# A change to a kernel

A Trainium2 kernel in raw Bass. Each change is traced through the code before it is run; then its result is given, and at the end why.

## The inputs

From the reference program:

~~~python
D_MODEL = 1024
BATCH = 1
SEQ = 1024
DEPTH = 1
SSM_GROUP = 16
SSM_GROUPS = 32
SSM_WIDTH = SSM_GROUP * SSM_GROUPS
SSM_STATE = 64
HEAD_DIM = 64
HEADS_PER_GROUP = 8
ATTN_PATTERNS = ((128, 1), (512, 4), (2048, 16))
N_ATTN_GROUPS = 3
ATTN_WIDTH = HEADS_PER_GROUP * HEAD_DIM
QKV_WIDTH = N_ATTN_GROUPS * ATTN_WIDTH
QBLK = 128
IN_WIDTH = SSM_WIDTH + 3 * QKV_WIDTH + 2 * D_MODEL
SPLIT_POINTS = (SSM_WIDTH, SSM_WIDTH + QKV_WIDTH, SSM_WIDTH + 2 * QKV_WIDTH,
                SSM_WIDTH + 3 * QKV_WIDTH, SSM_WIDTH + 3 * QKV_WIDTH + D_MODEL)
N_EXPERTS = 64
TOP_K = 8
N_EXPERT_GROUPS = 8
TOPK_GROUPS = 4
EXPERT_HIDDEN = 256
SHARED_HIDDEN = 256
ROUTED_SCALE = 2.5
DISPATCH_BLK = 128
LN_EPS = 1e-5
DEEPNORM_ALPHA = (2 * DEPTH) ** 0.25
DEEPNORM_BETA = (8 * DEPTH) ** -0.25
kernel_name = "s5_dilated_attn_gated_moe_deepnorm"
~~~

The reference program's inputs, by name, type and shape:

~~~text
x: float32 [1, 1024, 1024]
w_in: float32 [1, 1024, 7168]
b_in: float32 [1, 7168]
ssm_lam_re: float32 [1, 32, 64]
ssm_lam_im: float32 [1, 32, 64]
ssm_log_dt: float32 [1, 32]
ssm_b_re: float32 [1, 32, 64, 16]
ssm_b_im: float32 [1, 32, 64, 16]
ssm_c_re: float32 [1, 32, 16, 64]
ssm_c_im: float32 [1, 32, 16, 64]
ssm_d: float32 [1, 32, 16]
w_glu: float32 [1, 512, 512]
w_br_ssm: float32 [1, 512, 1024]
w_br_attn: float32 [1, 512, 1024]
w_out: float32 [1, 1024, 1024]
ln1_g: float32 [1, 1024]
ln1_b: float32 [1, 1024]
router_w: float32 [1, 1024, 64]
router_bias: float32 [1, 64]
exp_w_gate: float32 [1, 64, 1024, 256]
exp_w_up: float32 [1, 64, 1024, 256]
exp_w_down: float32 [1, 64, 256, 1024]
sh_w_gate: float32 [1, 1024, 256]
sh_w_up: float32 [1, 1024, 256]
sh_w_down: float32 [1, 256, 1024]
ln2_g: float32 [1, 1024]
ln2_b: float32 [1, 1024]
~~~

## The kernel

This version passes the check below. Parts that the changes do not touch are left out, as marked.

~~~python
from contextlib import ExitStack
import numpy as np
import concourse.bass as bass
from concourse import mybir
F32 = mybir.dt.float32
F32R = mybir.dt.float32r
BF16 = mybir.dt.bfloat16
FP16 = mybir.dt.float16
I32 = mybir.dt.int32
ALU = mybir.AluOpType
ACT = mybir.ActivationFunctionType
AX = mybir.AxisListType
P = 128
D = 1024
L = 1024
KD = D // P
NT = L // P
SSM_W, SSM_C, SSM_G, SSM_N = 512, 16, 32, 64
# ... lines 19 to 22 left out
NG, NH, DH = 3, 8, 64
HP = NH // 2
QKV = NG * NH * DH
IN_W = SSM_W + 3 * QKV + 2 * D
C_Q, C_K, C_V, C_GS, C_GA = SSM_W, SSM_W + QKV, SSM_W + 2 * QKV, SSM_W + 3 * QKV, SSM_W + 3 * QKV + D
NB_COL = IN_W // P
ROW = DH + 2
NE, EH = 64, 256
# ... lines 31 to 39 left out
        self.eng, self.sem, self.base, self.n = eng, sem, 0, 0
# ... lines 41 to 49 left out
        self.before, self.n, self.per_turn = self.base + self.n, 0, per_turn
# ... lines 51 to 54 left out
def mm3(eng, out, lh, ll, rh, rl, first, last):
    eng.matmul(out, lh, rh, start=first, stop=False, skip_group_check=True)
    eng.matmul(out, lh, rl, start=False, stop=False, skip_group_check=True)
    return eng.matmul(out, ll, rh, start=False, stop=last, skip_group_check=True)
# ... lines 59 to 66 left out
    def sb(self, name, shape, dt=F32):
        return self.stack.enter_context(self.nc.sbuf_tensor(name, shape, dt))
    def ps(self, name, shape, dt=F32):
        return self.stack.enter_context(self.nc.psum_tensor(name, shape, dt))
    def sem(self, name):
        self.sems.append(self.nc.alloc_semaphore(name))
        return self.sems[-1]
def constants(nc, m):
# ... lines 75 to 81 left out
    def write(pool):
        ch = Chain(pool, chain_sem)
# ... lines 84 to 87 left out
        ch(pool.iota(odd, pattern=[[-1, P]], base=0, channel_multiplier=1, allow_small_or_imprecise_dtypes=True))
# ... lines 89 to 94 left out
        ch(pool.affine_select(out=ident, in_=ident, compare_op=ALU.not_equal, fill=1.0, base=0,
                              pattern=[[-1, P]], channel_multiplier=1))
        ch(pool.affine_select(out=band, in_=band, compare_op=ALU.is_ge, fill=-NEG, base=0,
                              pattern=[[1, 2 * P]], channel_multiplier=-1))
        ch(pool.affine_select(out=pair, in_=pair, compare_op=ALU.is_ge, fill=-NEG, base=0,
                              pattern=[[-1, P]], channel_multiplier=1))
        ch.sync()
        ch(pool.affine_select(out=band, in_=band, compare_op=ALU.is_ge, fill=-NEG, base=P,
                              pattern=[[-1, 2 * P]], channel_multiplier=1))
        ch.sync()
        pool.sem_inc(c["ready"], 1)
    return c, write
def s5_parameters(pool, sem, t, out):
    ch = Chain(pool, sem)
# ... lines 109 to 161 left out
    pool.sem_inc(t["den_ready"], 1)
# ... lines 163 to 188 left out
def mixer_input(nc, m, cst, io, xT_hi, xT_lo, keep, scr):
    with ExitStack() as stack:
# ... lines 191 to 200 stand in the diff
        lam_rows = a.sb("lam_rows", [PAIRS, 3, P])
        dt_rows = a.sb("dt_rows", [PAIRS, 2])
# ... lines 203 to 224 left out
        d_row = a.sb("d_row", [SSM_C, SSM_G, SSM_C])
        ps_x = a.ps("ps_x", [P, 4, 512])
# ... lines 227 to 237 stand in the diff
        staged, turned, copied_u, copied_w = a.sem("s5_staged"), a.sem("s5_turned"), a.sem("s5_ut"), a.sem("s5_wt")
        k_done, k_copied, v_done, v_copied = a.sem("s5_k"), a.sem("s5_kc"), a.sem("s5_v"), a.sem("s5_vc")
# ... lines 240 to 242 left out
        w_d = io["w_in"][0].rearrange("(q k) n -> q k n", k=KD)
        b_row = io["b_in"]
        TURNS = SSM_G // 4
        ps_ut = ps_u[:, 0].rearrange("p a (b c) -> p (a b) c", b=2)
        ps_wt = ps_u[:, 1].rearrange("p a (b c) -> p a b c", b=2)
        ps_k = ps_u[:, 2].rearrange("p a (b c) -> p (a b) c", b=2)
# ... lines 249 to 258 stand in the diff
            fr, fi = (par[n][:, :].unsqueeze(2).broadcast_to((P, PAIRS, SSM_C)) for n in ("fac_re", "fac_im"))
            pb = [prod[j][:, 0:PAIRS * SSM_C].rearrange("p (a c) -> p a c", c=SSM_C) for j in range(2)]
            for part, op in enumerate((ALU.subtract, ALU.add)):
                ch(dve.tensor_tensor(pb[0], b_raw[:, part, :, :], fr, ALU.mult))
                ch.do(dve.tensor_tensor(pb[1], b_raw[:, 1 - part, :, :], fi, ALU.mult))
                ch.do(dve.tensor_tensor(b_bar[:, part, :, :], pb[0], pb[1], op))
        def s5_outputs(dve, ch, step):
            W4 = (P, PAIRS, T + 1, SSM_C)
            pp = [prod[j][:, 0:PAIRS * (T + 1) * SSM_C].rearrange("p (a t c) -> p a t c", t=T + 1, c=SSM_C) for j in range(2)]
            cc = [c_col[:, j, :, :].unsqueeze(2).broadcast_to(W4) for j in range(2)]
            power = [par[n][:, :, :].unsqueeze(3).broadcast_to(W4) for n in ("pow_re", "pow_im")]
            part, step = divmod(step, 3)
            if step < 2:
                if (part, step) == (0, 0):
                    dve.wait_ge(p_copied, N_PAR)
                ch.do(dve.tensor_tensor(pp[step], cc[step], power[(step + part) % 2], ALU.mult))
            elif part == 0:
                ch.do(dve.tensor_tensor(c_pow[:, 0], pp[0], pp[1], ALU.subtract))
            else:
                ch.do(dve.scalar_tensor_tensor(out=c_pow[:, 1], in0=pp[0], scalar=-1.0, in1=pp[1],
                                               op0=ALU.mult, op1=ALU.subtract))
                dve.sem_inc(cpow_ready, 1)
# ... lines 281 to 295 stand in the diff
                sp.dma_start(scr["k_pad"][:, :, 0:KP0], zeros[:, :].unsqueeze(1).broadcast_to((SSM_C, SSM_G, KP0))).then_inc(stored, 16)
                sp.wait_ge(kd_ready, 1)
# ... lines 298 to 300 left out
            def _(pool):
# ... lines 302 to 308 left out
                pool.sem_inc(par_ready, 1)
# ... lines 310 to 314 left out
            def _(pe):
# ... lines 316 to 337 left out
                pe.wait_ge(ld_par, 16 * (2 + 8 + 1))
# ... lines 339 to 356 stand in the diff
                    for g in range(4):
# ... lines 358 to 379 left out
                    ins.then_inc(v_done, 1)
            @block.scalar
            def _(act):
# ... lines 383 to 386 left out
                for j, n in enumerate(("ssm_b_re", "ssm_b_im")):
                    act.dma_start(b_raw[:, j, :, :], io[n][0].rearrange("(a g) n c -> (g n) a c", g=2)).then_inc(ld_par, 16)
                for j, n in enumerate(("ssm_c_re", "ssm_c_im")):
                    for half in range(2):
                        for g in range(2):
                            act.dma_start(c_rows[:, j, half, SSM_N * g:SSM_N * g + SSM_N],
                                          io[n][0, 16 * half + g:16 * half + 16:2].rearrange("a c n -> a c n")).then_inc(ld_par, 16)
                act.dma_start(d_row[:, :, :], io["ssm_d"].rearrange("o g c -> o (g c)").broadcast_to((SSM_C, SSM_G * SSM_C))
                              .rearrange("p (g c) -> p g c", c=SSM_C)).then_inc(ld_par, 16)
                act.dma_start(bias_u[:, :], b_row[:, 0:SSM_W].broadcast_to((P, SSM_W))).then_inc(ld_bias, 16)
                act.wait_ge(ld_dt, 16)
                act.activation(lam_rows[:, 2, :].rearrange("a (g n) -> a g n", g=2),
                               dt_rows[:, :].unsqueeze(2).broadcast_to((PAIRS, 2, SSM_N)), ACT.Copy).then_inc(dt_ready, 1)
                act.wait_ge(p_turned, 1)
                act.activation(keep["bias_T"][:, :], ps_x[:, 2, 0:NB_COL], ACT.Copy).then_inc(lam_copied, 1)
                for j in range(3):
                    act.activation(lam_raw[:, j, :], ps_x[:, 3, 32 * j:32 * j + PAIRS], ACT.Copy).then_inc(lam_copied, 1)
                for n in range(2 * NT):
                    act.wait_ge(x_turned, n + 1)
# ... lines 406 to 412 stand in the diff
                for j in range(4):
                    act.activation(c_col[:, j // 2, 8 * (j % 2):8 * (j % 2) + 8, :],
                                   ps_x[:, 2, P * j:P * j + P].rearrange("p (a c) -> p a c", c=SSM_C), ACT.Copy).then_inc(p_copied, 1)
                for n in range(WR, 2 * KD):
                    split_hi(act, n)
                with act.Fori(0, TURNS) as it:
                    act.wait_ge(turned, it + 1)
                    act.wait_ge(ut_kept, it)
                    act.wait_ge(v_done, it)
                    act.activation(ut_stage[:, :, :], ps_ut, ACT.Copy).then_inc(copied_u, 1)
                    act.activation(wt_stage[:, :, :, :], ps_wt, ACT.Copy).then_inc(copied_w, 1)
                    act.wait_ge(k_done, it + 1)
                    act.activation(k_resp[:, bass.ds(4 * it, 4), :], ps_k[0:SSM_C, :, :], ACT.Copy).then_inc(k_copied, 1)
            @block.vector
            def _(dve):
# ... lines 428 to 435 stand in the diff
                    dve.tensor_tensor(xT_lo[:, 4 * h:4 * h + 4, s:L:NT], ps_x[:, n % 4, :].rearrange("p (k t) -> p k t", k=4),
                                      xT_hi[:, 4 * h:4 * h + 4, s:L:NT].bitcast(F32), ALU.subtract).then_inc(x_lo_made, 1)
# ... lines 438 to 464 stand in the diff
                        dve.wait_ge(turned, it)
                    for j in range(2):
                        for n, (w, part) in enumerate((("re", 0), ("im", 1), ("re", 1), ("im", 0))):
                            power = par["rpow_" + w][:, bass.ds(2 * it + j, 1), :].rearrange("p o s -> p (o s)")
                            ins = dve.tensor_tensor(w_prod[:, n, j, :].rearrange("p (s c) -> p s c", s=T),
                                                    power.unsqueeze(2).broadcast_to((P, T, SSM_C)),
                                                    b_bar[:, part, bass.ds(2 * it + j, 1), :].broadcast_to((P, T, SSM_C)), ALU.mult)
# ... lines 472 to 487 left out
                def keep_states(it):
                    dve.wait_ge(v_done, it + 1)
# ... lines 490 to 496 left out
                ch.end_loop(TURNS - 1)
                keep_states(TURNS - 1)
                dve.wait_ge(k_copied, TURNS)
                eye = ident[0:SSM_C, 0:SSM_C].unsqueeze(1).broadcast_to((SSM_C, SSM_G, SSM_C))
                ch.do(dve.tensor_tensor(d_row[:, :, :], d_row[:, :, :], eye, ALU.mult))
                dve.tensor_tensor(k_resp[:, :, 0:SSM_C], k_resp[:, :, 0:SSM_C], d_row[:, :, :],
                                  ALU.add).then_inc(kd_ready, 1)
# ... lines 504 to 515 stand in the diff
        qk_hi = [a.sb(n + "_w_hi", [P, KD, P], F32R) for n in "qk"]
        qk_lo = [a.sb(n + "_w_lo", [P, KD, P], F32R) for n in "qk"]
# ... lines 518 to 523 left out
        o_stage = a.sb("o_stage", [P, NBLK, 2 * ROW])
        scan_prod = a.sb("scan_prod", [P, 2, 2 * PAIRS])
# ... lines 526 to 532 stand in the diff
        bias_ready, pads_ready = a.sem("q_bias_ready"), a.sem("k_low_pads")
        proj_done, proj_hi, proj_lo, k_twice = a.sem("proj_done"), a.sem("proj_hi"), a.sem("proj_lo"), a.sem("k_twice")
        s_ready, m_ready, p_ready = a.sem("scores_ready"), a.sem("max_ready"), a.sem("probs_ready")
        t_ready = a.sem("turned_ready")
        tc_even, tc_odd = a.sem("probs_T_even"), a.sem("probs_T_odd")
        o_ready, o_evac = a.sem("o_ready"), a.sem("o_evac")
# ... lines 539 to 541 left out
        w_d = io["w_in"][0].rearrange("(q k) n -> q k n", k=KD)
        b_d = io["b_in"]
# ... lines 544 to 549 left out
        def tokens(rows, g, blk):
            if g == 0:
                return rows[:, P * blk:P * blk + P]
            if g == 1:
                nb, r = divmod(blk, 4)
                at = 512 * nb + r
                return rows[:, at:at + 4 * (P - 1) + 1:4]
            return rows[:, blk:L:8]
        def block_cols(g, blk, before=False):
# ... lines 559 to 570 left out
        def unit(w):
            h, u = divmod(w, NU)
            return h, u // 2, u % 2
# ... lines 574 to 581 stand in the diff
        def sp_load_qk(sp, n):
            if n == 1:
                sp.dma_start(k_first, weights_of(1)).then_inc(ld_k0, 16)
                return
            if n == 2:
                sp.wait_ge(qk_lo_made, 1)
            if n > 2:
                sp.wait_ge(qk_lo_made, n)
            sp.dma_start(qk_raw[:, :, :], weights_of(n)).then_inc(ld_qk, 16)
# ... lines 591 to 601 left out
        def sp_turn(sp, h):
            for half in range(2):
# ... lines 604 to 606 left out
                sp.wait_ge(o_evac, NU * h + 8 * (half + 1))
                sp.wait_ge(p_ready, NU * h + 8 * (half + 1))
# ... lines 609 to 611 left out
        def act_split(act, n):
# ... lines 613 to 621 left out
            act.activation(qk_hi[which][:, :, :], raw_of(n), ACT.Copy, scale=1.0 if which else -LO).then_inc(qk_hi_made, 1)
# ... lines 623 to 631 left out
        def pe_project(pe, step, h):
            quarter, part = divmod(step, 4)
            which, half = divmod(quarter, 2)
            if part == 0:
                if half == 0:
                    pe.wait_ge(qk_lo_made, 2 * h + which + 1)
                if 4 * h + quarter >= 2:
                    pe.wait_ge(proj_lo, 2 * (4 * h + quarter - 1))
            for k in (2 * part, 2 * part + 1):
                ins = mm3(pe, ps_p[:, half, :], qk_hi[which][:, k, :], qk_lo[which][:, k, :],
                          xT_hi[:, k, 512 * half:512 * half + 512], xT_lo[:, k, 512 * half:512 * half + 512],
                          k == 0, k == KD - 1)
            if part == 3:
                ins.then_inc(proj_done, 1)
# ... lines 646 to 648 left out
        def act_high(act, h, which, half):
# ... lines 650 to 653 left out
            if h >= 2:
                act.wait_ge(s_ready, NU * (h - 1))
            for h2 in range(2):
                rows = rows_of(h2)
                act.activation(half_out(two[h2][rows, :], g, half), half_in(ps_p[rows, half, :], g), ACT.Identity,
                               bias=bias_of(which, h, rows)).then_inc(proj_hi, 1)
        def dve_low(dve, h, which, half):
            n, g, par = 4 * h + 2 * which + half, h // HP, h % 2
            for h2 in range(2):
# ... lines 663 to 666 left out
                dve.scalar_tensor_tensor(out=half_out(out, g, half), in0=half_in(ps_p[rows, half, :], g), scalar=bias_of(which, h, rows),
                                         in1=half_out(two[rows, :], g, half).bitcast(F32), op0=ALU.add, op1=ALU.subtract).then_inc(proj_lo, 1)
# ... lines 669 to 673 left out
        def pe_score(pe, w):
            h, blk, h2 = unit(w)
            g, par, before = h // HP, h % 2, has_before(h // HP, blk)
# ... lines 677 to 683 stand in the diff
            pe.matmul(out, q, k_two[par][h2][:, block_cols(g, blk, before)], start=True, stop=False)
# ... lines 685 to 691 stand in the diff
            ins.then_inc(t_ready, 1)
        def pe_values(pe, w):
# ... lines 694 to 699 stand in the diff
            for j, kb in enumerate(blocks):
                ins = pe.matmul(ps_o[:, w % 2, 0:DH], probs_T[:, w % 2, P * j:P * j + P],
# ... lines 702 to 720 stand in the diff
            if w % NU % 8 == 0 and h:
                dve.wait_ge(stored[w % NU // 8], 16 * h)
# ... lines 723 to 727 left out
            dve.tensor_tensor_reduce(out=probs[:, w % 2, 0:n], in0=ps_st[:, w % 2, 0:n], in1=mask, scale=1.0, scalar=-4.0 * NEG,
                                     op0=ALU.add, op1=ALU.min, accum_out=o_stage[:, blk, at:at + 1]).then_inc(m_ready, 1)
        def dve_turned(dve, w):
            n = width(w)
            dve.wait_ge(t_ready, w + 1)
            if w >= 2:
                dve.wait_ge(o_ready, w - 1)
            dve.tensor_copy(probs_T[:, 1, 0:n], ps_st[:, 3, 0:n]).then_inc(tc_odd, 1)
        def dve_values(dve, w):
            h, blk, h2 = unit(w)
            dve.wait_ge(o_ready, w + 1)
            dve.tensor_copy(o_stage[:, blk, ROW * h2:ROW * h2 + DH], ps_o[:, w % 2, 0:DH]).then_inc(o_evac, 1)
        def dve_units(dve, g):
            for w in range(GU * g, GU * (g + 1) + 2):
                h, u = divmod(w, NU)
                own = w < GU * (g + 1)
                if own:
                    dve_max(dve, w)
                if GU * g <= w - 1 < GU * (g + 1) and (w - 1) % 2:
                    dve_turned(dve, w - 1)
# ... lines 748 to 759 stand in the diff
            act.wait_ge(m_ready, w + 1)
            act.activation(probs[:, w % 2, 0:n], probs[:, w % 2, 0:n], ACT.Exp, scale=-1.0,
                           bias=o_stage[:, blk, at + 1:at + 2],
                           accum_out=o_stage[:, blk, at:at + 1]).then_inc(p_ready, 1)
        def act_turned(act, w):
            n = width(w)
            act.wait_ge(t_ready, w + 1)
            if w >= 2:
                act.wait_ge(o_ready, w - 1)
            act.activation(probs_T[:, 0, 0:n], ps_st[:, 2, 0:n], ACT.Copy).then_inc(tc_even, 1)
        def act_units(act, g):
            for w in range(GU * g, GU * (g + 1) + 1):
                h, u = divmod(w, NU)
                own = w < GU * (g + 1)
                if own:
                    act_exp(act, w)
                if w - 1 >= GU * g and (w - 1) % 2 == 0:
                    act_turned(act, w - 1)
# ... lines 778 to 802 stand in the diff
                    sp.wait_ge(stored[half], 16 * TURNS)
            @block.tensor
            def _(pe):
# ... lines 806 to 829 stand in the diff
                for n in range(2):
                    act_split(act, n)
                for half in range(2):
                    act_high(act, 0, 0, half)
                act_split(act, 2)
# ... lines 835 to 848 stand in the diff
                b_q = keep["bias_T"][:, C_Q // P:C_Q // P + TURNS]
                dve.tensor_scalar(b_q, b_q, -LO, 0.0, ALU.mult, ALU.add).then_inc(bias_ready, 1)
# ... lines 851 to 855 left out
                for half in range(2):
                    if half == 0:
# ... lines 858 to 874 stand in the diff
                for j in range(2):
# ... lines 876 to 892 left out
def branch_outputs(nc, m, cst, io, keep, scr, ya_hi, ya_lo, y_tok):
    with ExitStack() as stack:
# ... lines 895 to 914 left out
        TURNS = SSM_G // 4
        with nc.Block() as block:
# ... lines 917 to 935 left out
            def _(pe):
# ... lines 937 to 944 left out
                for it in range(TURNS):
                    if it % (TURNS // 2) == 0:
                        pe.wait_ge(ld_c[2 * it // TURNS], 16 * 2)
                        pe.wait_ge(ld_k[2 * it // TURNS], 16 * T)
# ... lines 949 to 964 left out
            def _(act):
                for s in range(NT + 2):
# ... lines 967 to 979 left out
                    if s >= 2:
                        n = s - 2
                        act.wait_ge(ya_turned, n + 1)
                        act.activation(ya_hi[:, :, n:L:NT], ps_a[:, n % 2, :].rearrange("p (c t) -> p c t", c=4), ACT.Copy).then_inc(ya_hi_made, 1)
# ... lines 984 to 1034 left out
def gated_ssm(nc, m, cst, io, y_tok, y_T, y_hi, y_lo):
    with ExitStack() as stack:
        a = Memory(nc, stack)
        sig = y_tok.rearrange("p s c -> p (s c)").rearrange("p (k t) -> p k t", k=4)
        w_raw = a.sb("glu_raw", [P, 4, SSM_W])
        w_hi, w_lo = a.sb("glu_hi", [P, 4, SSM_W], F32R), a.sb("glu_lo", [P, 4, SSM_W], F32R)
        ps = a.ps("ps_glu", [P, 4, 512])
        ps_z = a.ps("ps_z", [P, 2, 512])
        ld, w_hi_made, w_lo_made = a.sem("ld_glu"), a.sem("glu_hi_made"), a.sem("glu_lo_made")
# ... lines 1044 to 1048 left out
        bank = lambda s: ps[:, s % 4, :].rearrange("p (c t) -> p c t", c=4)
# ... lines 1050 to 1108 left out
def merge(nc, m, cst, io, xT_hi, xT_lo, y2, ya, keep, merged):
    with ExitStack() as stack:
# ... lines 1111 to 1119 left out
        bias = a.sb("m_bias", [P, 2])
# ... lines 1121 to 1132 left out
        half = lambda h: slice(512 * h, 512 * h + 512)
# ... lines 1134 to 1136 left out
        def split_lo(dve, w, n):
            dve.wait_ge(hi_made[w], n)
            dve.tensor_tensor(lo[w][:, :, :], raw[w][:, :, :], hi[w][:, :, :].bitcast(F32), ALU.subtract).then_inc(lo_made[w], 1)
# ... lines 1140 to 1244 left out
        act.activation(self.rows(s), self.rows(s), ACT.Identity, bias=self.agg[:, s, 5:6], scale=self.agg[:, s, 4:5]).then_inc(self.normal, 1)
# ... lines 1246 to 1251 left out
def output_projection(nc, m, cst, io, merged, scr):
    with ExitStack() as stack:
        a = Memory(nc, stack)
        m_hi, m_lo = a.sb("m_hi", [P, KD, L], F32R), a.sb("m_lo", [P, KD, L], F32R)
        w_raw = a.sb("wo_raw", [P, 2, D])
        w_hi, w_lo = a.sb("wo_hi", [P, KD, D], F32R), a.sb("wo_lo", [P, KD, D], F32R)
# ... lines 1258 to 1260 left out
        ld_w, ld_x = [a.sem("ld_wo0"), a.sem("ld_wo1")], a.sem("ld_wox")
# ... lines 1262 to 1265 left out
        w_d = io["w_out"][0].rearrange("(j p) n -> p j n", p=P)
# ... lines 1267 to 1339 left out
def route_and_share(nc, m, cst, io, scr, tab):
    with ExitStack() as stack:
        a = Memory(nc, stack)
        xT_hi, xT_lo = a.sb("x1T_hi", [P, KD, L], F32R), a.sb("x1T_lo", [P, KD, L], F32R)
# ... lines 1344 to 1358 left out
        bias = a.sb("rt_bias", [P, NE])
# ... lines 1360 to 1398 left out
        with nc.Block() as block:
# ... lines 1400 to 1555 left out
            def _(dve):
                ch = Chain(dve, dve_sem)
                tt, ts = dve.tensor_tensor, dve.tensor_scalar
                def split_lo(o, r, hh, n):
                    dve.wait_ge(w_hi_made, n)
                    tt(o[:, :, :], r, hh[:, :, :].bitcast(F32), ALU.subtract).then_inc(w_lo_made, 1)
# ... lines 1562 to 1653 left out
def experts(nc, m, cst, io, scr, tab):
    with ExitStack() as stack:
# ... lines 1656 to 1701 left out
        with nc.Block() as block:
# ... lines 1703 to 1722 left out
            def _(pool):
# ... lines 1724 to 1748 left out
                def turn(n, j, ahead1, ahead2, pair):
# ... lines 1750 to 1772 left out
            def _(pe):
# ... lines 1774 to 1791 left out
                def turn(n, j, ahead1, ahead2, pair):
# ... lines 1793 to 1833 left out
            def _(act):
# ... lines 1835 to 1847 left out
                def turn(n, j, ahead1, ahead2, pair):
# ... lines 1849 to 1891 left out
            def _(dve):
# ... lines 1893 to 1895 left out
                def split_lo(n, w, j, piece):
                    dve.wait_ge(hi_made, 6 * n + 2 * w + piece + 1)
                    cols = slice(1024 * piece, 1024 * piece + 1024)
                    tt(lo[j][w][:, cols], raw[j][w][:, cols], hi[j][w][:, cols].bitcast(F32), ALU.subtract).then_inc(lo_made, 1)
# ... lines 1900 to 1933 left out
                def turn(n, j, ahead1, ahead2):
# ... lines 1935 to 2014 left out
def hybrid_layer(nc, io, scr, out):
    with ExitStack() as stack:
        m = Memory(nc, stack)
        cst, cst["write"] = constants(nc, m)
        with ExitStack() as mixer:
# ... lines 2020 to 2025 left out
            with ExitStack() as branches:
                b = Memory(nc, branches)
                xT_hi, xT_lo = b.sb("xT_hi", [P, KD, L], F32R), b.sb("xT_lo", [P, KD, L], F32R)
# ... lines 2029 to 2043 left out
def kernel(**inputs):
# ... lines 2045 to 2048 left out
    for name, value in inputs.items():
        arr = np.ascontiguousarray(value)
        arrays["in_" + name] = arr
        io[name] = nc.dram_tensor("in_" + name, arr.shape, mybir.dt.from_np(arr.dtype), kind="ExternalInput").ap()
# ... lines 2053 to 2061 left out
~~~

## The check

Each version is built for the chip and then run in the instruction-level simulator with its race detector on. The run must end, and the outputs must be finite and agree with the reference within bounds. A version can fail by a data race, a semaphore race, a deadlock, NaN or inf, wrong values, a read of memory that it has not written, or a refusal by the build. The simulator fills memory that was never written with NaN and refuses most reads of bytes that still belong to an earlier tile.

## Change 1, to the kernel above

~~~diff
--- before.py
+++ after.py
@@ -191,10 +191,10 @@
         a = Memory(nc, stack)
         XR = 2
         x_tok = a.sb("x_tok", [P, XR, D])
-        w_raw = a.sb("u_w_raw", [P, KD, 256])
-        WR = 4
-        w_hi = a.sb("u_w_hi", [P, WR, 256], F32R)
-        w_lo = a.sb("u_w_lo", [P, WR, 256], F32R)
+        RAW, WR = 4, 2
+        w_raw = a.sb("u_w_raw", [P, RAW, SSM_W])
+        w_hi = a.sb("u_w_hi", [P, WR, SSM_W], F32R)
+        w_lo = a.sb("u_w_lo", [P, WR, SSM_W], F32R)
         bias_u = a.sb("bias_u", [P, SSM_W])
         bias_rows = a.sb("bias_rows", [NB_COL, P])
         u_tok = keep["u_tok"]
@@ -227,11 +227,12 @@
         ps_u = a.ps("ps_u", [P, NT // 2, 2, 256])
         ld_x = [a.sem(f"ld_x{j}") for j in range(XR)]
         ld_dt, dt_ready, ld_lam, lam_copied = (a.sem(n) for n in ("ld_dt", "dt_ready", "ld_lam", "lam_copied"))
-        ld_w, ld_par, ld_bias = a.sem("ld_uw"), a.sem("ld_par"), a.sem("ld_bias")
+        ld_w = [a.sem(f"ld_uw{j}") for j in range(RAW)]
+        ld_par, ld_bias = a.sem("ld_par"), a.sem("ld_bias")
         x_turned, x_hi_made, x_lo_made = a.sem("x_turned"), a.sem("x_hi_made"), a.sem("x_lo_made")
         p_turned, p_copied = a.sem("p_turned"), a.sem("p_copied")
         w_hi_made, w_lo_made, w_used = a.sem("uw_hi_made"), a.sem("uw_lo_made"), a.sem("uw_used")
-        u_evac = a.sem("u_evac")
+        u_done, u_evac = a.sem("u_done"), a.sem("u_evac")
         den_ready, rden_ready, par_ready = a.sem("den_ready"), a.sem("rden_ready"), a.sem("par_ready")
         pool_ch, dve_ch = a.sem("mi_pool_ch"), a.sem("mi_dve_ch")
         cpow_ready, zero_ready = a.sem("cpow_ready"), a.sem("zero_ready")
@@ -249,10 +250,10 @@
         ps_v = ps_u[:, 3].rearrange("p a (b c) -> p a b c", b=2)
         N_PAR = 4
         def split_hi(act, n):
-            act.wait_ge(ld_w, 16 * (n // KD + 1))
+            act.wait_ge(ld_w[n % RAW], 16 * (n // RAW + 1))
             if n >= WR:
                 act.wait_ge(w_used, n - WR + 1)
-            act.activation(w_hi[:, n % WR, :], w_raw[:, n % KD, :], ACT.Copy).then_inc(w_hi_made, 1)
+            act.activation(w_hi[:, n % WR, :], w_raw[:, n % RAW, :], ACT.Copy).then_inc(w_hi_made, 1)
         def s5_inputs(dve, ch):
             dve.wait_ge(par_ready, 1)
             dve.wait_ge(ld_par, 16 * (2 + 8 + 1))
@@ -281,15 +282,18 @@
         with nc.Block() as block:
             @block.sync
             def _(sp):
+                def load_w(n):
+                    if n >= RAW:
+                        sp.wait_ge(w_lo_made, n - RAW + 1)
+                    sp.dma_start(w_raw[:, n % RAW, :], w_d[:, n % KD, 0:SSM_W]).then_inc(ld_w[n % RAW], 16)
                 for s in range(NT):
                     if s >= XR:
                         sp.wait_ge(x_turned, 2 * (s - XR + 1))
                     sp.dma_start(x_tok[:, s % XR, :], x_d[:, s, :]).then_inc(ld_x[s % XR], 16)
-                    if s == 0:
-                        sp.dma_start(w_raw[:, :, :], w_d[:, :, 0:256]).then_inc(ld_w, 16)
-                sp.wait_ge(w_hi_made, KD)
-                sp.wait_ge(w_lo_made, KD)
-                sp.dma_start(w_raw[:, :, :], w_d[:, :, 256:512]).then_inc(ld_w, 16)
+                    if s < RAW:
+                        load_w(s)
+                for n in range(RAW, 2 * KD):
+                    load_w(n)
                 sp.wait_ge(cpow_ready, 1)
                 sp.dma_start(scr["c_pow"], c_pow[:, :, :, :, :].rearrange("p a b c d -> p (a b c d)")).then_inc(stored, 16)
                 sp.wait_ge(zero_ready, 1)
@@ -339,18 +343,21 @@
                 for j in range(4):
                     ins = pe.transpose(ps_x[:, 2, P * j:P * j + P], c_rows[:, j // 2, j % 2, :], ident[:, :])
                 ins.then_inc(p_turned, 1)
-                for half in range(2):
-                    if half:
-                        pe.wait_ge(u_evac, NT)
-                    for k in range(KD):
-                        n = half * KD + k
-                        pe.wait_ge(w_hi_made, n + 1)
-                        pe.wait_ge(w_lo_made, n + 1)
-                        for s in range(NT):
-                            ins = mm3(pe, ps_u[:, s // 2, s % 2, :], xT_hi[:, k, s:L:NT], xT_lo[:, k, s:L:NT],
-                                      w_hi[:, n % WR, :], w_lo[:, n % WR, :], k == 0 and s % 2 == 0, k == KD - 1)
-                        ins.then_inc(w_used, 1)
-                pe.wait_ge(u_evac, 2 * NT)
+                for n in range(2 * KD):
+                    half, k = divmod(n, KD)
+                    pe.wait_ge(w_lo_made, n + 1)
+                    for s in range(4 * half, 4 * half + 4):
+                        if half and k == 0:
+                            pe.wait_ge(u_evac, s - 3)
+                        ins = mm3(pe, ps_u[:, s % 4, :, :].rearrange("p a b -> p (a b)"), xT_hi[:, k, s:L:NT], xT_lo[:, k, s:L:NT],
+                                  w_hi[:, n % WR, :], w_lo[:, n % WR, :], k == 0, k == KD - 1)
+                        if k == KD - 1:
+                            ins.then_inc(u_done, 1)
+                        elif s % 4 == 3:
+                            ins.then_inc(w_used, 1)
+                    if k == KD - 1:
+                        pe.sem_inc(w_used, 1)
+                pe.wait_ge(u_evac, NT)
                 pe.wait_ge(cpow_ready, 1)
                 with pe.Fori(0, TURNS) as it:
                     pe.wait_ge(staged, it + 1)
@@ -406,7 +413,7 @@
                     s, h = n // 2, n % 2
                     act.activation(xT_hi[:, 4 * h:4 * h + 4, s:L:NT],
                                    ps_x[:, n % 4, :].rearrange("p (k t) -> p k t", k=4), ACT.Copy).then_inc(x_hi_made, 1)
-                    if n == 1:
+                    if n == 3:
                         for k in range(WR):
                             split_hi(act, k)
                 act.wait_ge(p_turned, 2)
@@ -428,8 +435,12 @@
                 ch = Chain(dve, dve_ch)
                 def split_lo(n):
                     dve.wait_ge(w_hi_made, n + 1)
-                    dve.tensor_tensor(w_lo[:, n % WR, :], w_raw[:, n % KD, :], w_hi[:, n % WR, :].bitcast(F32),
+                    dve.tensor_tensor(w_lo[:, n % WR, :], w_raw[:, n % RAW, :], w_hi[:, n % WR, :].bitcast(F32),
                                       ALU.subtract).then_inc(w_lo_made, 1)
+                def evacuate(s):
+                    dve.wait_ge(u_done, s + 1)
+                    dve.tensor_tensor(u_tok[:, s, :], ps_u[:, s % 4, :, :].rearrange("p a b -> p (a b)"), bias_u[:, :],
+                                      ALU.add).then_inc(u_evac, 1)
                 for n in range(2 * NT):
                     dve.wait_ge(x_hi_made, n + 1)
                     s, h = n // 2, n % 2
@@ -438,27 +449,27 @@
                     if n == 4:
                         for k in range(WR):
                             split_lo(k)
-                for n in range(WR, KD):
+                for n in range(WR, 2 * KD):
+                    if n == KD + 1:
+                        dve.wait_ge(ld_bias, 16)
+                        for s in range(2):
+                            evacuate(s)
                     split_lo(n)
-                    if n == WR:
+                    if n == KD - 3:
                         dve.wait_ge(den_ready, 1)
                         dve.reciprocal(rden[:, :], scratch[:, 11, :]).then_inc(rden_ready, 1)
-                dve.wait_ge(ld_bias, 16)
-                for half in range(2):
-                    dve.wait_ge(w_used, KD * (half + 1))
-                    for s in range(NT):
-                        dve.tensor_tensor(u_tok[:, s, 256 * half:256 * half + 256], ps_u[:, s // 2, s % 2, :],
-                                          bias_u[:, 256 * half:256 * half + 256], ALU.add).then_inc(u_evac, 1)
-                    if half == 0:
-                        for n in range(KD, 2 * KD):
-                            split_lo(n)
-                            if n == KD + 3:
-                                s5_inputs(dve, ch)
-                            if n > KD + 3:
-                                s5_outputs(dve, ch, n - KD - 4)
-                        for step in (4, 5):
-                            s5_outputs(dve, ch, step)
-                dve.wait_ge(u_evac, 2 * NT)
+                    if n == KD + 1:
+                        for s in range(2, 4):
+                            evacuate(s)
+                    if n == KD + 3:
+                        s5_inputs(dve, ch)
+                    if n > KD + 3:
+                        s5_outputs(dve, ch, n - KD - 4)
+                for step in (4, 5):
+                    s5_outputs(dve, ch, step)
+                for s in range(4, NT):
+                    evacuate(s)
+                dve.wait_ge(u_evac, NT)
                 dve.wait_ge(zero_ready, 2)
                 def stage(it, first=False):
                     if not first:
@@ -504,12 +515,12 @@
 def attention(nc, m, cst, io, xT_hi, xT_lo, keep, scr):
     with ExitStack() as stack:
         a = Memory(nc, stack)
-        WR = 3
+        RAW, WR = 3, 2
         NBLK, NU, TURNS = 8, 16, NG * HP
         GU = NU * HP
-        w_raw = a.sb("v_w_raw", [P, KD, 256])
-        w_hi = a.sb("v_w_hi", [P, WR, 256], F32R)
-        w_lo = a.sb("v_w_lo", [P, WR, 256], F32R)
+        w_raw = a.sb("v_w_raw", [P, RAW, 512])
+        w_hi = a.sb("v_w_hi", [P, WR, 512], F32R)
+        w_lo = a.sb("v_w_lo", [P, WR, 512], F32R)
         bias_v = a.sb("bias_v", [P, 512])
         v_cur = keep["u_tok"]
         qk_raw = a.sb("qk_w_raw", [P, KD, P])
@@ -526,7 +537,7 @@
         ps_st = a.ps("ps_st", [P, 4, 512])
         ps_o = a.ps("ps_o", [P, 2, 512])
         ps_p = a.ps("ps_p", [P, 2, 512])
-        ld_vw, ld_bv = a.sem("ld_vw"), a.sem("ld_bv")
+        ld_vw, ld_bv, v_done = [a.sem(f"ld_vw{j}") for j in range(RAW)], a.sem("ld_bv"), a.sem("v_done")
         ld_qk, ld_k0 = a.sem("ld_qkw"), a.sem("ld_k0w")
         vw_hi_made, vw_lo_made, vw_used, v_evac = a.sem("vw_hi_made"), a.sem("vw_lo_made"), a.sem("vw_used"), a.sem("v_evac")
         qk_hi_made, qk_lo_made = a.sem("qkw_hi_made"), a.sem("qkw_lo_made")
@@ -574,8 +585,59 @@
         def width(w):
             h, blk, h2 = unit(w)
             return 256 if has_before(h // HP, blk) else P
-        def sp_load_v(sp, g, half):
-            sp.dma_start(w_raw[:, :, :], w_d[:, :, C_V + 512 * g + 256 * half:C_V + 512 * g + 256 * half + 256]).then_inc(ld_vw, 16)
+        def sp_load_v(sp, n):
+            g, k = n // (2 * KD), n % KD
+            if n >= RAW:
+                sp.wait_ge(vw_lo_made, n - RAW + 1)
+            sp.dma_start(w_raw[:, n % RAW, :], w_d[:, k, C_V + 512 * g:C_V + 512 * g + 512]).then_inc(ld_vw[n % RAW], 16)
+        def sp_load_bias(sp, g):
+            if g:
+                sp.wait_ge(v_evac, NBLK * g)
+            sp.dma_start(bias_v[:, :], b_d[:, C_V + 512 * g:C_V + 512 * g + 512].broadcast_to((P, 512))).then_inc(ld_bv, 16)
+        def act_split_v(act, n):
+            act.wait_ge(ld_vw[n % RAW], 16 * (n // RAW + 1))
+            if n >= WR:
+                act.wait_ge(vw_used, n - WR + 1)
+            act.activation(w_hi[:, n % WR, :], w_raw[:, n % RAW, :], ACT.Copy).then_inc(vw_hi_made, 1)
+        def dve_split_v(dve, n):
+            dve.wait_ge(vw_hi_made, n + 1)
+            dve.tensor_tensor(w_lo[:, n % WR, :], w_raw[:, n % RAW, :], w_hi[:, n % WR, :].bitcast(F32),
+                              ALU.subtract).then_inc(vw_lo_made, 1)
+        def dve_evacuate_v(dve, g, blk):
+            dve.wait_ge(v_done, NBLK * g + blk + 1)
+            if blk == 0:
+                dve.wait_ge(ld_bv, 16 * (g + 1))
+                if g:
+                    dve.wait_ge(o_ready, GU * g)
+            dve.tensor_tensor(v_cur[:, blk, :], ps_st[:, blk % 4, :], bias_v[:, :], ALU.add).then_inc(v_evac, 1)
+        def pe_v_step(pe, g, half, k, banks):
+            n = 2 * KD * g + KD * half + k
+            pe.wait_ge(vw_lo_made, n + 1)
+            for bank in banks:
+                blk = 4 * half + bank
+                if k == 0 and half:
+                    pe.wait_ge(v_evac, NBLK * g + bank + 1)
+                if k == 0 and not half and g:
+                    if bank < 2:
+                        pe.wait_ge(m_ready, GU * g - 1 + bank)
+                    else:
+                        pe.wait_ge((tc_even, tc_odd)[bank - 2], GU * g // 2)
+                lhs = [tokens(x[:, k, :], g, blk) for x in (xT_hi, xT_lo)]
+                ins = mm3(pe, ps_st[:, bank, :], lhs[0], lhs[1], w_hi[:, n % WR, :], w_lo[:, n % WR, :], k == 0, k == KD - 1)
+                if k == KD - 1:
+                    ins.then_inc(v_done, 1)
+            if banks[-1] == 3:
+                if k == KD - 1:
+                    pe.sem_inc(vw_used, 1)
+                else:
+                    ins.then_inc(vw_used, 1)
+        def pe_values_weights(pe, g):
+            for k in range(2 if g else 0):
+                pe_v_step(pe, g, 0, k, (2, 3))
+            for k in range(2 if g else 0, KD):
+                pe_v_step(pe, g, 0, k, range(4))
+            for k in range(KD):
+                pe_v_step(pe, g, 1, k, range(4))
         def weights_of(n):
             which, h = n % 2, n // 2
             return w_d[:, :, (C_Q, C_K)[which] + P * h:(C_Q, C_K)[which] + P * h + P]
@@ -677,7 +739,9 @@
             if w % NU == 0:
                 pe.wait_ge(proj_lo, 8 * (h + 1))
                 pe.wait_ge(k_twice, 4 * (h + 1))
-            if w >= 2:
+            if w % GU < 2:
+                pe.wait_ge(v_evac, NBLK * g + 5 + w % GU)
+            elif w >= 2:
                 pe.wait_ge(m_ready, w - 1)
             out = ps_st[:, w % 2, 0:width(w)]
             q = q_two[par][h2][:, block_cols(g, blk)]
@@ -685,7 +749,9 @@
             pe.matmul(out, q, k_low[par][h2][:, block_cols(g, blk, before)], start=False, stop=True).then_inc(s_ready, 1)
         def pe_turn_probs(pe, w):
             pe.wait_ge(p_ready, w + 1)
-            if w >= 2:
+            if w % GU < 2:
+                pe.wait_ge(v_evac, NBLK * (w // GU) + 7 + w % GU)
+            elif w >= 2:
                 pe.wait_ge((tc_even, tc_odd)[w % 2], w // 2)
             for j in range(width(w) // P):
                 ins = pe.transpose(ps_st[:, 2 + w % 2, P * j:P * j + P], probs[:, w % 2, P * j:P * j + P], ident[:, :])
@@ -694,6 +760,8 @@
             h, blk, h2 = unit(w)
             g, hp = divmod(h, HP)
             pe.wait_ge((tc_even, tc_odd)[w % 2], w // 2 + 1)
+            if w % GU == 0:
+                pe.wait_ge(v_evac, NBLK * (g + 1))
             if w >= 2:
                 pe.wait_ge(o_evac, w - 1)
             blocks = [block_before(g, blk), blk] if has_before(g, blk) else [blk]
@@ -702,19 +770,30 @@
                                 v_cur[:, kb, P * hp + DH * h2:P * hp + DH * h2 + DH],
                                 start=(j == 0), stop=(j == len(blocks) - 1))
             ins.then_inc(o_ready, 1)
+        EARLY = 3
+        def projected(h, u):
+            turn, step = (h + 2, u + EARLY - NU) if u + EARLY >= NU else (h + 1, u + EARLY)
+            return (turn, step) if turn < TURNS else None
         def pe_units(pe, g):
-            for w in range(GU * g, GU * (g + 1) + 2):
-                if w < GU * (g + 1):
-                    h, u = divmod(w, NU)
-                    pe_score(pe, w)
-                    if h + 1 < TURNS:
-                        steps = (2 * u, 2 * u + 1) if u < 2 else (u + 2,) if u < 14 else ()
-                        for step in steps:
-                            pe_project(pe, step, h + 1)
-                if GU * g <= w - 1 < GU * (g + 1):
+            last = GU * (g + 1)
+            for w in range(GU * g, last):
+                h, u = divmod(w, NU)
+                pe_score(pe, w)
+                if projected(h, u):
+                    turn, step = projected(h, u)
+                    pe_project(pe, step, turn)
+                if w - 1 >= GU * g:
                     pe_turn_probs(pe, w - 1)
                 if w - 2 >= GU * g:
                     pe_values(pe, w - 2)
+            more = g + 1 < NG
+            if more:
+                pe_v_step(pe, g + 1, 0, 0, (0, 1))
+            pe_turn_probs(pe, last - 1)
+            pe_values(pe, last - 2)
+            if more:
+                pe_v_step(pe, g + 1, 0, 1, (0, 1))
+            pe_values(pe, last - 1)
         def dve_max(dve, w):
             h, blk, h2 = unit(w)
             g, n = h // HP, width(w)
@@ -748,12 +827,14 @@
                 if w - 2 >= GU * g:
                     dve_values(dve, w - 2)
                 if own and h + 1 < TURNS:
-                    if u in (3, 7, 11, 15):
+                    if u in (2, 6, 10, 14):
                         dve_low(dve, h + 1, u // 8, u // 4 % 2)
                     if u == 1:
                         dve_split(dve, 2 * h + 3)
                     if u == 9 and h + 2 < TURNS:
                         dve_split(dve, 2 * h + 4)
+                if own and h % HP == HP - 1 and h + 1 < TURNS and u in (5, 8):
+                    dve_split_v(dve, 2 * KD * (g + 1) + u // 8)
         def act_exp(act, w):
             h, blk, h2 = unit(w)
             n, at = width(w), ROW * h2 + DH
@@ -778,25 +859,30 @@
                 if own and h + 1 < TURNS:
                     if u == 0:
                         act_split(act, 2 * h + 3)
-                    if u in (2, 6, 10, 14):
+                    if u in (1, 5, 9, 13):
                         act_high(act, h + 1, u // 8, u // 4 % 2)
                     if u == 8 and h + 2 < TURNS:
                         act_split(act, 2 * h + 4)
+                if own and h % HP == HP - 1 and h + 1 < TURNS and u in (4, 7):
+                    act_split_v(act, 2 * KD * (g + 1) + u // 7)
         with nc.Block() as block:
             @block.sync
             def _(sp):
                 for n in range(2):
                     sp_load_qk(sp, n)
-                sp_load_v(sp, 0, 0)
-                for n in (2, 3):
-                    sp_load_qk(sp, n)
+                sp_load_bias(sp, 0)
+                for n in range(RAW):
+                    sp_load_v(sp, n)
+                sp_load_qk(sp, 2)
                 for g in range(NG):
-                    sp.wait_ge(vw_lo_made, 2 * KD * g + KD)
-                    sp_load_v(sp, g, 1)
-                    sp.wait_ge(v_evac, 8 * g + 4)
+                    for n in range(2 * KD * g + RAW, 2 * KD * (g + 1)):
+                        sp_load_v(sp, n)
+                        if n == RAW:
+                            sp_load_qk(sp, 3)
                     if g + 1 < NG:
-                        sp.wait_ge(vw_lo_made, 2 * KD * (g + 1))
-                        sp_load_v(sp, g + 1, 0)
+                        sp_load_bias(sp, g + 1)
+                        for n in range(2 * KD * (g + 1), 2 * KD * (g + 1) + RAW):
+                            sp_load_v(sp, n)
                     for h in range(HP * g, HP * (g + 1)):
                         sp_turn(sp, h)
                 for half in range(2):
@@ -806,24 +892,10 @@
                 for step in range(16):
                     pe_project(pe, step, 0)
                 for g in range(NG):
-                    for half in range(2):
-                        if g and not half:
-                            pe.wait_ge(v_evac, 8 * g)
-                            pe.wait_ge(m_ready, GU * g)
-                            pe.wait_ge(o_evac, GU * g)
-                            pe.wait_ge(tc_odd, GU * g // 2)
-                            pe.wait_ge(tc_even, GU * g // 2)
-                        for k in range(KD):
-                            n = 2 * KD * g + KD * half + k
-                            pe.wait_ge(vw_lo_made, n + 1)
-                            for blk in range(NBLK):
-                                if half and k == 0 and blk % 2 == 0:
-                                    pe.wait_ge(v_evac, 8 * g + blk // 2 + 1)
-                                lhs = [tokens(x[:, k, :], g, blk) for x in (xT_hi, xT_lo)]
-                                ins = mm3(pe, ps_st[:, blk // 2, 256 * (blk % 2):256 * (blk % 2) + 256], lhs[0], lhs[1],
-                                          w_hi[:, n % WR, :], w_lo[:, n % WR, :], k == 0 and blk % 2 == 0, k == KD - 1)
-                            ins.then_inc(vw_used, 1)
-                    pe.wait_ge(v_evac, 8 * (g + 1))
+                    pe_values_weights(pe, g)
+                    if g == 0:
+                        for step in range(EARLY):
+                            pe_project(pe, step, 1)
                     pe_units(pe, g)
             @block.scalar
             def _(act):
@@ -835,14 +907,8 @@
                 for half in range(2):
                     act_high(act, 0, 1, half)
                 for g in range(NG):
-                    if g:
-                        act.wait_ge(v_evac, 8 * g)
-                    act.dma_start(bias_v[:, :], b_d[:, C_V + 512 * g:C_V + 512 * g + 512].broadcast_to((P, 512))).then_inc(ld_bv, 16)
-                    for n in range(2 * KD * g, 2 * KD * (g + 1)):
-                        act.wait_ge(ld_vw, 16 * (n // KD + 1))
-                        if n >= WR:
-                            act.wait_ge(vw_used, n - WR + 1)
-                        act.activation(w_hi[:, n % WR, :], w_raw[:, n % KD, :], ACT.Copy).then_inc(vw_hi_made, 1)
+                    for n in range(2 * KD * g + (WR if g else 0), 2 * KD * (g + 1)):
+                        act_split_v(act, n)
                     act_units(act, g)
             @block.vector
             def _(dve):
@@ -858,17 +924,18 @@
                         dve.wait_ge(pads_ready, 4)
                     dve_low(dve, 0, 1, half)
                 for g in range(NG):
-                    for half in range(2):
-                        for n in range(2 * KD * g + KD * half, 2 * KD * g + KD * half + KD):
-                            dve.wait_ge(vw_hi_made, n + 1)
-                            dve.tensor_tensor(w_lo[:, n % WR, :], w_raw[:, n % KD, :], w_hi[:, n % WR, :].bitcast(F32),
-                                              ALU.subtract).then_inc(vw_lo_made, 1)
-                        dve.wait_ge(vw_used, 2 * KD * g + KD * (half + 1))
-                        dve.wait_ge(ld_bv, 16 * (g + 1))
-                        bias = bias_v[:, 256 * half:256 * half + 256].unsqueeze(1).broadcast_to((P, 2, 256))
-                        for j in range(4):
-                            dve.tensor_tensor(v_cur[:, 2 * j:2 * j + 2, 256 * half:256 * half + 256],
-                                              ps_st[:, j, :].rearrange("p (b c) -> p b c", b=2), bias, ALU.add).then_inc(v_evac, 1)
+                    first = 2 * KD * g
+                    for n in range(first + (WR if g else 0), first + KD + 1):
+                        dve_split_v(dve, n)
+                    for blk in range(2):
+                        dve_evacuate_v(dve, g, blk)
+                    dve_split_v(dve, first + KD + 1)
+                    for blk in range(2, 4):
+                        dve_evacuate_v(dve, g, blk)
+                    for n in range(first + KD + 2, first + 2 * KD):
+                        dve_split_v(dve, n)
+                    for blk in range(4, NBLK):
+                        dve_evacuate_v(dve, g, blk)
                     dve_units(dve, g)
             @block.gpsimd
             def _(pool):
~~~

### Trace

1. Hunks in order.
- mixer_input buffers: `w_raw` [P,4,512], `w_hi`/`w_lo` [P,2,512]; `ld_w` becomes four semaphores; `u_done` is new.
- `split_hi`, `load_w`: ring slot n%4; loads 0..3 inside the x loop, 4..15 after it.
- PE u projection: bank s%4, full 512 columns, `u_done` per block, `pe.sem_inc(w_used, 1)` at k=7; final `u_evac` wait NT.
- ACT first splits move to n==3; DVE gains `evacuate` and a reordered loop.
- attention: `w_raw` [P,3,512], WR=2, three `ld_vw`, `v_done`; new helper functions for the V projection in `ps_st` banks 0..3.
- `pe_score`, `pe_turn_probs`, `pe_values`: new `v_evac` waits.
- `projected`, EARLY=3, new tail of `pe_units`; `dve_low` at u=2,6,10,14; `act_high` at u=1,5,9,13; early V splits; SP, PE, ACT, DVE main loops rewritten.

2. Shapes and space. Mixer per partition: old 8+4+4 = 16 KiB, new 8+4+4 = 16 KiB. Attention: old 8+3+3 = 14 KiB, new 6+4+4 = 14 KiB. `ps_u[:, s%4]` is 2×256 fp32, one 2 KiB bank, within the 512-column limit; `start` at k==0 opens one group per bank. `evacuate` takes one PSUM input. Five semaphores more in the mixer, three in attention; the total cannot be formed from the printed lines.

3. `w_raw` ring, mixer. Load n≥4 waits `w_lo_made` ≥ n-3, so split_lo(n-4) is complete, and it waited on `w_hi_made` for the ACT read. `ld_w[n%4]` ≥ 16·(n//4+1): n=5 needs 32 on slot 1, with one DMA in flight per slot. Closed.

4. `w_used` counting. For k<7 the s%4==3 matmul increments; for k=7 the matmuls increment `u_done` and `pe.sem_inc(w_used, 1)` follows. Total 16. Does the eighth increment mean step 7 is complete? `split_hi(9)` runs `act.wait_ge(w_used, n - WR + 1)` = 8, then writes `w_hi[:, 1, :]`. Step n=7 reads `w_hi[:, 7 % 2, :]` = slot 1 in all its `mm3` calls. The eighth increment is the standalone `sem_inc`. The Trainium skill, "PSUM — Partial Sum Buffer", states that a sequencer-only instruction waits only for earlier instructions to be dispatched, so a trailing increment is no completion signal. Other waits in `split_hi(9)`: only `ld_w[1]` ≥ 48, which follows `w_lo_made` ≥ 6 and says nothing of step 7's matmuls. ACT's earlier wait, `w_used` ≥ 7 in split_hi(8), covers step 6 only. So ACT's write of slot 1 is not ordered after the twelve matmuls of step 7 that read it or `w_lo`. The passing code uses `sem_inc` after `ch.do` or `ch.sync()` chain calls; here no chain call or wait precedes it. The old code attached `w_used` to the matmul for every step. This is a write-after-read race on `w_hi`.

5. Same slot, `w_lo`. split_lo(9) is preceded by evacuate(0), (1), waiting `u_done` ≥ 2, so blocks 0 and 1 are complete; blocks 2 and 3 of step 7 still read `w_lo` slot 1, and the wait for `w_hi_made` ≥ 10 inherits the gap of step 4. A second unordered pair.

6. Semaphore order. The `sem_inc` can land before the increment attached to step 6's last matmul, if that is still in flight when step 7 is dispatched; a wait for 7 could then be met by another increment. Step 7 waits `w_lo_made` ≥ 8, which follows `w_used` ≥ 6 only, so step 6 can still be running. This is possible, and would be reported as a semaphore race; split_hi(8) then writes slot 0 under step 6.

7. Mixer deadlock. PE step 8 waits `w_lo_made` ≥ 9 and `u_evac` ≥ s-3 = 1..4. DVE: split_lo(8), evacuate 0,1, split_lo(9), evacuate 2,3. split_lo(9) needs `w_used` ≥ 8, raised before step 8. No cycle. Reciprocal at n=5 waits `den_ready` from Pool, whose lines are left out. SP load 4 comes after all x loads and needs split_lo(0), done at n==4 of the x loop. ACT splits 2..15 come after `p_turned` ≥ 2, as before. Final `u_evac` count is 8 = NT on both engines.

8. Attention V projection, g=0. `act_split_v(9)` waits `vw_used` ≥ 8; the eighth is `pe.sem_inc(vw_used, 1)` at k=7. The fault of step 4 recurs; also n=17 waits for 16, the second `sem_inc`, though that split sits at unit u=7 of h=3, after `m_ready` waits that follow later PE completions. For g≥1, steps k=0,1 are split into banks (0,1) and (2,3); only the call with `banks[-1] == 3` increments, so 16 per group.

9. Bank reuse. `v_evac` counts 8 per group. Score w=0 writes bank 0 after `v_evac` ≥ 5 (block 4 read); w=1 bank 1 after 6; turns into banks 2, 3 after 7, 8. At g=1 bank 0 waits `m_ready` ≥ 63 (unit 62 read), bank 1 ≥ 64; banks 2, 3 wait `tc_even`, `tc_odd` ≥ 32. `v_cur` is rewritten after `o_ready` ≥ 64. `bias_v` is reloaded after `v_evac` ≥ 8g. All closed by those lines.

10. Projection schedule. u=0..12 gives turn h+1, steps 3..15; u=13..15 gives turn h+2, steps 0..2. Quarters end at u=0,4,8,12; `act_high` follows at 1,5,9,13, `dve_low` at 2,6,10,14. At h=10, u=0: turn 11 < 12, kept; u=13: turn 12, dropped. Turn 1 step 0 waits `qk_lo_made` ≥ 3 and `proj_lo` ≥ 6; the initial DVE splits are left out. Turn h+2 step 0 at u=13 needs `qk_lo_made` ≥ 2h+5, made by split 2h+4 at u=9. Step 8 at u=5 needs 2h+4, made at u=1. Consistent.

11. SP order, g=0. `sp_load_qk(3)` after V load 3 waits `qk_lo_made` ≥ 3, before the V loop on DVE as far as printed. V loads 16..18 wait `vw_lo_made` ≥ 14..16, met before `sp_turn`. Loads 19 on come after turn 3 and need split 16 from unit 53. No cycle in the printed lines.

12. Weighing. No build refusal or deadlock follows from the printed lines. The first fault met is in mixer_input at step n=7: `pe.sem_inc(w_used, 1)` releases `split_hi(9)`, which overwrites `w_hi` slot 1 with nothing tying it to completion of step 7's matmuls. That missing order holds on every schedule; the semaphore reordering of step 6 comes slightly earlier but needs step 6 still in flight, so it ranks second. A pass needs the detector to treat the standalone increment as ordered after the matmuls complete. The forecast is a data race on `w_hi`.

Verdict before the run: it fails with a data race (chance of passing: 22 in 100).

### Result

The version failed with a semaphore race.

~~~text
SemaphoreRace: Activation (I-944) waits for semaphore $121 uw_used >= 7, which can be met by PE (I-666) (incremented it to 7) and also by PE (I-680) (incremented it to 8): on hardware the wait may pass after either.
~~~

## Trying a fix

Step 6 found this fault: Activation I-944 is the `uw_used` >= 7 wait, PE I-666 the attached seventh increment, I-680 the standalone eighth. The `sem_inc` needs completion of step 7 before it, which `u_done` counts. The `vw_used` twin of step 8 needs `v_done`.

~~~diff
--- before.py
+++ after.py
@@ -357,4 +357,5 @@
                             ins.then_inc(w_used, 1)
                     if k == KD - 1:
+                        pe.wait_ge(u_done, 4 * (half + 1))
                         pe.sem_inc(w_used, 1)
                 pe.wait_ge(u_evac, NT)
@@ -629,4 +630,5 @@
             if banks[-1] == 3:
                 if k == KD - 1:
+                    pe.wait_ge(v_done, NBLK * g + 4 * (half + 1))
                     pe.sem_inc(vw_used, 1)
                 else:
~~~

Each `sem_inc` now follows a wait met only when the fourth block's last matmul has completed, at `u_done` 4 or 8 and `v_done` 8g+4 or 8g+8. Matmuls complete in order, so increment seven precedes eight and both weight slots are free. The waits count increments already issued, so they add no cycle and no memory. The remaining risk is a fault in the rewritten attention schedule that the first message hid, partly in left-out lines. Chance of passing: 80 in 100.

The patched version passed the check.

The run confirms that `u_done` and `v_done` waits before the two `sem_inc` calls satisfy the check; the patched version was not run on a chip. It cures the fault and keeps the change. It gives up dispatching the next matmuls while a group's last ones finish. No run tested the `vw_used` hunk alone. In the mixer, the second `u_done` wait protects nothing in the printed lines: step 15 waits for `w_lo_made` >= 16, which follows the last `w_used` wait, in `split_hi(15)`, so the sixteenth increment already comes after every such wait.

## Why change 1 failed

The Trainium skill, "PSUM — Partial Sum Buffer", gives the rule: a sequencer-only increment waits for earlier instructions to be dispatched, not completed. In the passing kernel, `ins.then_inc(w_used, 1)` attached every `w_used` increment to a matmul, and matmuls complete in program order.

By that rule a chip is exposed too: ACT could overwrite `w_hi` slot 0 while step 6 reads it (not run).

The trace in hindsight. Step 6 found the reported race with the right value: "a wait for 7 could then be met by another increment". Step 12 went wrong in ranking it second because it "needs step 6 still in flight". That assumed the check reports a semaphore race only when the reordering occurs in the run. The message shows it objects when either increment can meet the wait. ACT also reaches `split_hi(8)`, waiting for 7, before `split_hi(9)`, waiting for 8.

Step 4's "`w_used` ≥ 7 in split_hi(8), covers step 6 only" is false for the same reason. Step 8 likewise names `act_split_v(9)` and misses `act_split_v(8)`, whose wait for `vw_used` >= 7 the standalone eighth increment can meet. It also left n=16 unchecked; that split waits for 15 at u=4 of h=3, and, like n=17, it sits after `m_ready` waits that follow both increments. Step 2's "Five semaphores more in the mixer" is a miscount: `ld_w` grows from one to four and `u_done` is new, which makes four; it has no bearing on the result.

The `w_hi` and `w_lo` races of steps 4 and 5, and the `vw_used` fault of step 8, were not reported; the patched version closes them by making PE wait on `u_done` and `v_done` before each standalone increment.

To carry over. Where a change puts a standalone `sem_inc` on a semaphore that matmuls otherwise increment on completion, check the wait for the count just below it first: the standalone increment can supply that count, and that wait comes before the one for its own count. The increment is safe for that wait if it is ordered after the wait, or after the increments that the wait counts.
